# A change to a kernel

A Trainium2 kernel in Tile for eight cores. Each change is traced through the code before it is run; then its result is given, and at the end why.

## The inputs

From the reference program:

~~~python
D_MODEL = 2048
BATCH = 1
SEQ = 256
DEPTH = 1
RET_HEADS = 8
RET_DK = 128
RET_DV = 256
RET_CHUNK = 128
ROPE_BASE = 10000.0
SWA_Q_HEADS = 16
SWA_KV_HEADS = 4
SWA_HEAD_DIM = 64
SWA_WINDOW = 128
SWA_BLOCK = 128
D_FF = 5632
CONV_WIDTH = 3
RMS_EPS = 1e-6
RET_QK_W = RET_HEADS * RET_DK
RET_V_W = RET_HEADS * RET_DV
SWA_Q_W = SWA_Q_HEADS * SWA_HEAD_DIM
SWA_KV_W = SWA_KV_HEADS * SWA_HEAD_DIM
IN_WIDTHS = (RET_QK_W, RET_QK_W, RET_V_W, RET_V_W, SWA_Q_W, SWA_KV_W, SWA_KV_W, D_MODEL, D_MODEL)
IN_WIDTH = sum(IN_WIDTHS)
IN_SPLITS = tuple(int(s) for s in np.cumsum(IN_WIDTHS)[:-1])
kernel_name = "hybrid_retention_swa_sink_convffn"
_drawn_inputs = setup_float32
def setup_float32(seed: int = 0) -> dict:
    key = jax.random.key(0)
    ks = jax.random.split(key, 16)
    f = jnp.float32
    L = DEPTH
    def nrm(k, shape, scale):
        return jax.random.normal(k, shape, f) * scale
    return {
        "x": jax.random.normal(ks[0], (BATCH, SEQ, D_MODEL), f),
        "g_pre_mix": 1.0 + nrm(ks[1], (L, D_MODEL), 0.02),
        "w_in": nrm(ks[2], (L, D_MODEL, IN_WIDTH), D_MODEL ** -0.5),
        "w_ret_o": nrm(ks[3], (L, RET_V_W, D_MODEL), RET_V_W ** -0.5),
        "w_swa_o": nrm(ks[4], (L, SWA_Q_W, D_MODEL), SWA_Q_W ** -0.5),
        "w_out": nrm(ks[5], (L, D_MODEL, D_MODEL), D_MODEL ** -0.5),
        "swa_sinks": nrm(ks[6], (L, SWA_Q_HEADS), 0.5),
        "g_post_mix": 1.0 + nrm(ks[7], (L, D_MODEL), 0.02),
        "g_pre_ffn": 1.0 + nrm(ks[8], (L, D_MODEL), 0.02),
        "w_up": nrm(ks[9], (L, D_MODEL, 2 * D_FF), D_MODEL ** -0.5),
        "conv_w": nrm(ks[10], (L, CONV_WIDTH, 2 * D_FF), CONV_WIDTH ** -0.5),
        "conv_b": nrm(ks[11], (L, 2 * D_FF), 0.01),
        "w_down": nrm(ks[12], (L, D_FF, D_MODEL), D_FF ** -0.5),
        "g_post_ffn": 1.0 + nrm(ks[13], (L, D_MODEL), 0.02),
    }
def setup_float32(seed=0):
    import zlib
    import numpy as np
    out = dict(_drawn_inputs(seed))
    spreads = {}
    factors = {'swa_sinks': 5.094,
     'g_post_mix': 3.433,
     'g_pre_ffn': 3.452,
     'conv_b': 6.883,
     'g_post_ffn': 4.806}
    for name, (base, spread) in spreads.items():
        noise = np.random.default_rng([zlib.crc32(name.encode()), seed]).standard_normal(out[name].shape)
        drawn = base * np.exp(spread * noise) if base else spread * noise
        out[name] = __import__('jax').numpy.asarray(drawn.astype(out[name].dtype))
    for name, factor in factors.items():
        out[name] = (out[name] * factor).astype(out[name].dtype)
    return out
def setup_inputs():
    return {k: jnp.asarray(v).astype(jnp.bfloat16) for k, v in setup_float32(0).items()}
~~~

## The kernel

This version passes the check below.

~~~python
import ml_dtypes
import numpy as np
import concourse.bass as bass
from concourse import mybir
BF = mybir.dt.bfloat16
F32 = mybir.dt.float32
ACT = mybir.ActivationFunctionType
OP = mybir.AluOpType
AX = mybir.AxisListType
RG = [list(range(8))]
EPS = 1e-6
KT = 16
WAXES = ("core_a", "core_b", "hbm")
def input_shard_spec():
    return {
        "w_ret_o": (None, None, WAXES),
        "w_swa_o": (None, None, WAXES),
        "w_out": (None, WAXES, None),
        "w_down": (None, WAXES, None),
    }
def _tables():
    d = 128
    inv = 1.0 / (10000.0 ** (np.arange(0, d, 2, dtype=np.float64) / d))
    ang = np.arange(256, dtype=np.float64)[:, None] * inv[None, :]
    cos, sin = np.cos(ang).T, np.sin(ang).T
    trig = np.zeros((128, 2, 256), np.float32)
    trig[:64, 0], trig[64:, 0] = cos, cos
    trig[:64, 1], trig[64:, 1] = sin, -sin
    gam = 1.0 - 2.0 ** (-5.0 - np.arange(8, dtype=np.float64))
    k = np.arange(128)[:, None]
    q = np.arange(256)[None, :]
    rel = q - k
    dec = np.where(rel[None] >= 0, gam[:, None, None] ** np.maximum(rel, 0)[None], 0.0) * (128.0 ** -0.5)
    qi = np.arange(128)[:, None]
    kj = np.arange(128)[None, :]
    msk = np.zeros((128, 2, 128), np.float32)
    msk[:, 0] = np.where(kj > qi, 0.0, -1e30)
    msk[:, 1] = np.where(kj <= qi, 0.0, -1e30)
    ident = np.eye(128, dtype=np.float32)
    p = np.arange(128)
    blk = (p[:, None] // 8 == p[None, :] // 8).astype(np.float32) / 2048.0
    return trig.reshape(128, 512), dec.astype(np.float32), msk.reshape(128, 256), ident, blk
def kernel(tc, ins, outs):
    with (
        tc.sbuf_pool(name="wp", bufs=1) as wp,
        tc.sbuf_pool(name="sb", bufs=1) as sb,
        tc.sbuf_pool(name="tp", bufs=3) as tp,
        tc.psum_pool(name="ps", bufs=4) as pm,
        tc.psum_pool(name="pb", bufs=4) as pb,
    ):
        with tc.manual_schedule():
            _body(tc, ins, outs, wp, sb, tp, pm, pb)
def _body(tc, ins, outs, wp, sb, tp, pm, pb):
    nc = tc.nc
    x = ins["x"][0]
    w_in, w_up = ins["w_in"][0], ins["w_up"][0]
    w_ret_o, w_swa_o, w_out, w_down = (ins[n][0] for n in ("w_ret_o", "w_swa_o", "w_out", "w_down"))
    out = outs[0][0]
    V, S, T, G = nc.vector, nc.scalar, nc.tensor, nc.gpsimd
    trig_n, dec_n, msk_n, ident_n, blk_n = _tables()
    d_trig = nc.inline_tensor(trig_n, name="c_trig")
    d_dec = nc.inline_tensor(dec_n, name="c_dec")
    d_cst = nc.inline_tensor(np.concatenate([ident_n, blk_n], axis=1).astype(ml_dtypes.bfloat16), name="c_cst")
    d_msk = nc.inline_tensor(msk_n.astype(ml_dtypes.bfloat16), name="c_msk")
    def mm_ps(shape, dtype=F32):
        return pm.tile(shape, dtype, name="mm", tag="mm")
    def sbt(name, shape, dtype=BF, tag=None):
        return sb.tile(shape, dtype, name=name, tag=tag or name)
    def f256(name, shape=(128, 256)):
        return tp.tile(list(shape), F32, name=name, tag="f256", bufs=10)
    def b256(name):
        return tp.tile([128, 256], BF, name=name, tag="b256", bufs=5)
    xs = [sbt(f"x{h}", [128, 2048], tag=f"row{h}") for h in range(2)]
    cst = sbt("cst", [128, 256])
    grow = sbt("grow", [16, 128])
    msk = sbt("msk", [128, 256])
    trig = sbt("trig", [128, 2, 256], F32)
    idb = cst[:, 0:128]
    nc.sync.dma_start(out=xs[0][:], in_=x[0:128, :])
    nc.sync.dma_start(out=xs[1][:], in_=x[128:256, :])
    nc.scalar.dma_start(out=cst[:], in_=d_cst[:, :])
    nc.scalar.dma_start(out=grow[:], in_=ins["g_pre_mix"][0].rearrange("(k p) -> k p", p=128))
    nc.scalar.dma_start(out=trig[:], in_=d_trig[:, :].rearrange("p (t n) -> p t n", t=2))
    nc.scalar.dma_start(out=msk[:], in_=d_msk[:, :])
    ones = sbt("ones", [128, 128], F32)
    nhalf = sbt("nhalf", [128, 1], F32)
    sq0, sq1 = sbt("sq0", [128, 256]), sbt("sq1", [128, 256])
    V.memset(ones[:], 1.0)
    V.memset(nhalf[:], -0.5)
    V.memset(sq0[:], 0.0)
    V.memset(sq1[:], 0.0)
    e1 = [sbt(f"e1_{h}", [128, 8, 384]) for h in range(2)]
    r1 = [sbt(f"r1_{h}", [128, 8, 256]) for h in range(2)]
    h2 = [sbt(f"h2_{h}", [128, 8, 256]) for h in range(2)]
    r2 = [t[:, :, 0:256] for t in e1]
    yo = r1
    pidg = nc.gpsimd.partition_id()
    dec = sbt("dec", [128, 256], F32)
    snk = sbt("snk", [128, 2])
    pid = nc.sync.partition_id()
    chain = []
    def ld(out, in_, depth=2, after=()):
        d = nc.sync.dma_start(out=out, in_=in_)
        deps = [chain[-depth]] if depth and len(chain) >= depth else []
        for a in (*deps, *after):
            tc.add_manual_dep(d.ins, a.ins.name,
                              mybir.DependencyInfo(mybir.DependencyClass.Sync, mybir.DependencyReason.DATA),
                              reason="load order")
        chain.append(d)
        return d
    def cols(base, width, idx=None, k0=0, k1=KT):
        idx = pid if idx is None else idx
        return w_in[k0 * 128:k1 * 128, bass.ds(idx * width + base, width)].rearrange("(k p) c -> p k c", p=128)
    wa0 = wp.tile([128, KT, 512], BF, name="wa0", tag="wa0")
    wa1 = wp.tile([128, KT, 512], BF, name="wa1", tag="wa1")
    wa2 = wp.tile([128, KT, 512], BF, name="wa2", tag="wa2")
    wa3 = wp.tile([128, KT, 256], BF, name="wa3", tag="wa3")
    w_ro = wp.tile([128, 16, 256], BF, name="w_ro")
    w_so = wp.tile([128, 8, 256], BF, name="w_so")
    w_o = wp.tile([128, 2, 2048], BF, name="w_o")
    kvh = pid // 2
    w_k, w_q, w_sk, w_sq = (wa0[:, :, o:o + 128] for o in (0, 128, 256, 384))
    w_vs, w_g, w_gr, w_gs = wa1[:, :, 0:320], wa2[:, :, 0:256], wa2[:, :, 256:512], wa3[:]
    ld(w_k, cols(1024, 128), 0)
    ld(w_q, cols(0, 128), 0)
    ld(wa0[:, :, 256:320], cols(7168, 64, kvh), 0)
    ld(w_sq, cols(6144, 128))
    for k0 in (0, 8):
        ld(wa1[:, k0:k0 + 8, 0:256], cols(2048, 256, None, k0, k0 + 8))
    ld(wa1[:, :, 256:320], cols(7424, 64, kvh))
    for base, w in ((4096, w_g), (7680, w_gr), (9728, w_gs)):
        for k0 in (0, 8):
            ld(w[:, k0:k0 + 8, :], cols(base, 256, None, k0, k0 + 8))
    sd = nc.sync.dma_start
    crow = sbt("crow", [44, 128])
    consts = []
    def bcast_rows(name):
        t = sbt(name, [128, 256])
        g = ins[name][0].rearrange("(g c) -> g c", c=256)
        consts.append(lambda: sd(out=t[:], in_=g.partition_broadcast(16)))
        return t
    gpost, gpre, gpost2 = (bcast_rows(n) for n in ("g_post_mix", "g_pre_ffn", "g_post_ffn"))
    xr = [sbt(f"xr{h}", [128, 256]) for h in range(2)]
    for h in range(2):
        consts.append(lambda h=h: sd(out=xr[h][:], in_=x[bass.ds(pid * 16 + h * 128, 16), :].rearrange(
            "a (g c) -> a g c", g=8)))
    for src, nj, o in ((ins["conv_w"][0], 3, 0), (ins["conv_b"], 1, 33)):
        for s in range(2):
            r0 = o + s * 5 * nj
            consts.append(lambda src=src, nj=nj, s=s, r0=r0: sd(
                out=crow[r0:r0 + 5 * nj, :],
                in_=src[:, bass.ds(pid * 704 + 5632 * s, 640)].rearrange("j (b p) -> j b p", p=128)))
            r1_ = o + 10 * nj
            consts.append(lambda src=src, nj=nj, s=s, r0=r1_: sd(
                out=crow[r0:r0 + nj, s * 64:s * 64 + 64], in_=src[:, bass.ds(pid * 704 + 5632 * s + 640, 64)]))
    def some_consts(n):
        for _ in range(min(n, len(consts))):
            consts.pop(0)()
    for k0 in (0, 8):
        ld(w_ro[:, k0:k0 + 8, :], w_ret_o[k0 * 128:(k0 + 8) * 128, :].rearrange("(k p) c -> p k c", p=128))
        some_consts(2)
    ld(w_so[:], w_swa_o.rearrange("(k p) c -> p k c", p=128))
    some_consts(2)
    for kb in range(2):
        ld(w_o[:, kb, :], w_out[kb * 128:(kb + 1) * 128, :])
        some_consts(2)
    w_u = [None] * 3
    for i in range(3):
        c0 = (0, 256, 448)[i]
        t = wp.tile([128, KT, 512], BF, name=f"w_u{i}", tag=f"wa{(0, 2, 1)[i]}")
        for k0 in (0, 8):
            for s in range(2):
                ld(t[:, k0:k0 + 8, s * 256:s * 256 + 256],
                   w_up[k0 * 128:(k0 + 8) * 128, bass.ds(pid * 704 + (5632 * s + c0), 256)].rearrange(
                       "(k p) c -> p k c", p=128))
                some_consts(2)
        w_u[i] = t
    w_d = []
    for i in range(3):
        t = wp.tile([128, 2, 2048], BF, name=f"w_d{i}", tag="wa3" if i == 2 else f"w_d{i}")
        for j in range(2):
            kp = 64 if i == 2 and j == 1 else 128
            r0 = (2 * i + j) * 128
            ld(t[0:kp, j, :], w_down[r0:r0 + kp, :])
        w_d.append(t)
    hT = sbt("hT", [128, KT, 256])
    rbc = sbt("rbc", [128, 256], F32)
    trg = sbt("trg", [128, 2, 256], F32)
    gcol = sbt("gcol", [128, 16], F32)
    idf, blk = sbt("idf", [128, 128], F32), sbt("blk", [128, 128], F32)
    epsc = sbt("epsc", [128, 1], F32)
    rstd, rstdh, ssx = (sbt(n, [128, 2], F32) for n in ("rstd", "rstdh", "ssx"))
    snkf = sbt("snkf", [128, 2], F32)
    snd = [sbt(f"snd{h}", [128, 384]) for h in range(2)]
    s0, s1 = sbt("s0", [128, 256]), sbt("s1", [128, 128])
    vv = [sbt(f"vv{h}", [128, 256]) for h in range(2)]
    sv = [sbt(f"sv{h}", [128, 2, 64]) for h in range(2)]
    skT = sbt("skT", [128, 256])
    thg = [sbt(f"thg{n}", [128, 2, 2, 128], F32) for n in range(2)]
    def exch(cc, i, dst, src, **kw):
        inc = cc.remote_dma_broadcast_einops(dst, src, remote_sem=cc.sems[i], **kw)
        cc.wait_inc(cc.sems[i], inc, acquire=[dst])
    def allgather(cc, i, dst, src):
        exch(cc, i, dst[:], src[:], repeat="R p f -> S p R f")
    def scatter(cc, i, dst, src):
        exch(cc, i, dst[:], src[:].rearrange("p (g c) -> p g c", g=8), rearrange="R (S a) g c -> S (a g) R c")
    fillers = []
    def fill(n):
        while n > 0 and fillers:
            try:
                n -= next(fillers[0])
            except StopIteration:
                fillers.pop(0)
    def drain(g):
        for _ in g:
            pass
        if g in fillers:
            fillers.remove(g)
    def proj(w, lo, wd):
        p = mm_ps([128, wd])
        for k in range(KT):
            T.matmul(p[:], w[:, k, :], hT[:, k, lo:lo + wd], start=(k == 0), stop=(k == KT - 1))
        return p
    def gates(n, s):
        w = (w_gr, w_gs)[s]
        p = pb.tile([128, 2, 128], F32, name="gp", tag="big")
        for b in range(2):
            for k in range(KT):
                T.matmul(p[:, b, :], w[:, k, b * 128:(b + 1) * 128], hT[:, k, n * 128:(n + 1) * 128],
                         start=(k == 0), stop=(k == KT - 1))
                yield 1
        gt = f256("gt", (128, 2, 128))
        V.tensor_tensor(gt[:], p[:], rbc[:, n * 128:(n + 1) * 128].unsqueeze(1).to_broadcast([128, 2, 128]), OP.mult)
        S.activation(thg[n][:, s], gt[:], ACT.Tanh, scale=0.5)
        yield 0
    def rope_a(p):
        a, b = f256("rope_a"), f256("rope_b")
        V.tensor_tensor(a[:], p[:], trg[:, 0, :], OP.mult)
        V.tensor_tensor(b[0:64, :], p[64:128, :], trg[64:128, 1, :], OP.mult)
        V.tensor_tensor(b[64:128, :], p[0:64, :], trg[0:64, 1, :], OP.mult)
        return a, b
    def rope(p, name):
        a, b = rope_a(p)
        q = sbt(name, [128, 256])
        V.tensor_tensor(q[:], a[:], b[:], OP.add)
        return q
    sw = {}
    def swa_scores(n):
        nk = 128 * (n + 1)
        p = mm_ps([128, 2, 256])
        for j, sq in enumerate((sq0, sq1)):
            T.matmul(p[:, j, 0:nk], sq[:, n * 128:(n + 1) * 128], skT[:, 0:nk], start=True, stop=True)
        mk = msk[:, 256 - nk:256].unsqueeze(1).to_broadcast([128, 2, nk])
        sc = tp.tile([128, 2, 256], F32, name="sc", tag="sm", bufs=4)
        V.scalar_tensor_tensor(sc[:, :, 0:nk], p[:, :, 0:nk], 0.125, mk, OP.mult, OP.add)
        sw[n] = dict(nk=nk, sc=sc)
    def swa_max(n):
        s = sw[n]
        nk, sc = s["nk"], s["sc"]
        m, d, nm = (tp.tile([128, 2], F32, name=i) for i in ("m", "d", "nm"))
        V.tensor_reduce(m[:], sc[:, :, 0:nk], AX.X, OP.max)
        V.tensor_tensor(m[:], m[:], snkf[:], OP.max)
        V.tensor_scalar(nm[:], m[:], -1.0, None, OP.mult)
        V.tensor_tensor(d[:], snkf[:], m[:], OP.subtract)
        e = tp.tile([128, 2, 256], F32, name="e", tag="sm", bufs=4)
        sm, es = (tp.tile([128, 2], F32, name=i) for i in ("smx", "es"))
        for j in range(2):
            S.activation(e[:, j, 0:nk], sc[:, j, 0:nk], ACT.Exp, bias=nm[:, j:j + 1], accum_out=sm[:, j:j + 1])
        S.activation(es[:], d[:], ACT.Exp)
        s.update(e=e, sm=sm, es=es)
    def swa_norm(n):
        s = sw[n]
        nk, e, sm, es = s["nk"], s["e"], s["sm"], s["es"]
        V.tensor_tensor(sm[:], sm[:], es[:], OP.add)
        V.reciprocal(sm[:], sm[:])
        pp = tp.tile([128, 2, 256], BF, name="pp", tag="smb", bufs=4)
        for j in range(2):
            V.tensor_scalar(pp[:, j, 0:nk], e[:, j, 0:nk], sm[:, j:j + 1], None, OP.mult)
        s["pp"] = pp
    def swa_trans(n):
        pp = sw[n]["pp"]
        pt = mm_ps([128, 2, 2, 128], BF)
        for j in range(2):
            for c in range(n + 1):
                T.transpose(pt[:, j, c, :], pp[:, j, c * 128:(c + 1) * 128], idb)
        pT = tp.tile([128, 2, 2, 128], BF, name="pT", tag="smb", bufs=4)
        S.copy(pT[:, :, 0:n + 1, :], pt[:, :, 0:n + 1, :])
        sw[n]["pT"] = pT
    def swa_out(n):
        pT = sw[n]["pT"]
        po = mm_ps([128, 2, 128])
        for j in range(2):
            for c in range(n + 1):
                T.matmul(po[:, j, :], sv[c][:].rearrange("p a c -> p (a c)"), pT[:, j, c, :],
                         start=(c == 0), stop=(c == n))
        S.copy(snd[n][0:64, 256:384], po[0:64, 0, :])
        S.copy(snd[n][64:128, 256:384], po[64:128, 1, :])
    rt_ = {}
    def ret_gate(n):
        p = mm_ps([128, 256])
        for k in range(KT):
            T.matmul(p[:], hT[:, k, n * 128:(n + 1) * 128], w_g[:, k, :], start=(k == 0), stop=(k == KT - 1))
        th, g2 = f256("th"), f256("g2")
        S.activation(th[:], p[:], ACT.Tanh, scale=rstdh[:, n:n + 1])
        V.scalar_tensor_tensor(g2[:], th[:], 1.0, p[:], OP.add, OP.mult)
        rt_[n] = dict(g2=g2)
    def ret_out(n):
        po = mm_ps([128, 256])
        if n == 0:
            T.matmul(po[:], s0[:, 0:128], vv[0][:], start=True, stop=True)
        else:
            T.matmul(po[:], s0[:, 128:256], vv[0][:], start=True, stop=False)
            T.matmul(po[:], s1[:], vv[1][:], start=False, stop=True)
        ss = tp.tile([128, 1], F32, name="ss")
        jk = b256("jk")
        S.activation(jk[:], po[:], ACT.Square, accum_out=ss[:])
        V.tensor_scalar(ss[:], ss[:], 1.0 / 256, EPS, OP.mult, OP.add)
        G.tensor_tensor(ss[:], ss[:], nhalf[:], OP.pow)
        rt_[n].update(po=po, ss=ss)
    def ret_scale(n):
        r = rt_[n]
        ss = r["ss"]
        V.tensor_tensor(ss[:], ss[:], rstdh[:, n:n + 1], OP.mult)
        rt = b256("rt")
        V.scalar_tensor_tensor(rt[:], r["po"][:], ss[:], r["g2"][:], OP.mult, OP.mult)
        r["rt"] = rt
    def ret_trans(n):
        rt = rt_[n]["rt"]
        pt = mm_ps([128, 2, 128], BF)
        for c in range(2):
            T.transpose(pt[:, c, :], rt[:, c * 128:(c + 1) * 128], idb)
        V.tensor_copy(snd[n][:, 0:256], pt[:].rearrange("p a c -> p (a c)"))
    mxs = {}
    def mix_in(n):
        pr = mm_ps([128, 2, 128])
        for b in range(2):
            for k in range(16):
                T.matmul(pr[:, b, :], w_ro[:, k, b * 128:(b + 1) * 128],
                         e1[n][:, k // 2, (k % 2) * 128:(k % 2 + 1) * 128], start=(k == 0), stop=(k == 15))
        m1 = f256("m1", (128, 2, 128))
        V.scalar_tensor_tensor(m1[:], thg[n][:, 0], 1.0, pr[:], OP.add, OP.mult)
        psw = mm_ps([128, 2, 128])
        for b in range(2):
            for k in range(8):
                T.matmul(psw[:, b, :], w_so[:, k, b * 128:(b + 1) * 128],
                         e1[n][:, k, 256:384], start=(k == 0), stop=(k == 7))
        m2 = f256("m2", (128, 2, 128))
        V.scalar_tensor_tensor(m2[:], thg[n][:, 1], 1.0, psw[:], OP.add, OP.mult)
        mx = tp.tile([128, 2, 128], BF, name="mx", tag="b256", bufs=5)
        V.tensor_tensor(mx[:], m1[:], m2[:], OP.add)
        mxs[n] = mx
    def evict4(part, nb, pw, scale=None):
        o = part[:, nb * 512:(nb + 1) * 512]
        if nb % 2 == 0:
            if scale is None:
                S.copy(o, pw[:])
            else:
                S.activation(o, pw[:], ACT.Copy, scale=scale)
        elif scale is None:
            V.tensor_copy(o, pw[:])
        else:
            V.tensor_scalar(o, pw[:], scale, None, OP.mult)
    def mix_out(cc, n):
        mx = mxs[n]
        part = sbt(f"part{n}", [128, 2048], tag=f"row{n}")
        for nb in range(4):
            pw = pb.tile([128, 512], F32, name="big", tag="big")
            for kb in range(2):
                T.matmul(pw[:], mx[:, kb, :], w_o[:, kb, nb * 512:(nb + 1) * 512], start=(kb == 0), stop=(kb == 1))
            evict4(part, nb, pw, 0.5)
        scatter(cc, 2 + n, r1[n], part)
    def rowsum(src):
        py = mm_ps([128, 256])
        for r in range(8):
            T.matmul(py[:], idb, src[:, r, :], start=(r == 0), stop=(r == 7))
        return py
    def rowstat(src):
        jk = b256("jk2")
        ss = tp.tile([128, 1], F32, name="ss2")
        rs = tp.tile([128, 1], F32, name="rs2")
        S.activation(jk[:], src, ACT.Square, accum_out=ss[:])
        yield rs
        pss = mm_ps([128, 1])
        T.matmul(pss[:], blk[:], ss[:], start=True, stop=True)
        V.tensor_scalar(rs[:], pss[:], EPS, None, OP.add)
        G.tensor_tensor(rs[:], rs[:], nhalf[:], OP.pow)
        yield rs
    x2 = [sbt(f"x2_{n}", [128, 256], F32) for n in range(2)]
    def norm1(cc, n):
        py = rowsum(r1[n])
        st = rowstat(py[:])
        next(st)
        yield
        rs = next(st)
        yield
        t = f256("t1")
        V.scalar_tensor_tensor(t[:], py[:], rs[:], gpost[:], OP.mult, OP.mult)
        V.tensor_tensor(x2[n][:], t[:], xr[n][:], OP.add)
        st = rowstat(x2[n][:])
        next(st)
        yield
        rs = next(st)
        yield
        hh = b256("hh")
        V.scalar_tensor_tensor(hh[:], x2[n][:], rs[:], gpre[:], OP.mult, OP.mult)
        yield
        pt = mm_ps([128, 2, 128], BF)
        for c in range(2):
            T.transpose(pt[:, c, :], hh[:, c * 128:(c + 1) * 128], idb)
        s2 = sbt(f"s2_{n}", [128, 256])
        V.tensor_copy(s2[:].rearrange("p (b g a) -> p b g a", b=2, g=8), pt[:].rearrange("p b (a g) -> p b g a", g=8))
        allgather(cc, 4 + n, h2[n], s2)
        yield
    ust = sbt("us", [128, 11, 258], tag="us")
    us = [ust[:, b, :] for b in range(11)]
    aT = [sbt(f"aT{h}", [128, 6, 128]) for h in range(2)]
    cc_ = sbt("ccol", [128, 44], F32)
    def ccol(j, b):
        if b < 10:
            c = (j * 5 if j < 3 else 33) + b % 5 + (b // 5) * (15 if j < 3 else 5)
        else:
            c = 30 + j if j < 3 else 43
        return cc_[:, c:c + 1]
    def up_block(n, b):
        if b < 10:
            c = b % 5
            t = w_u[c // 2]
            o = (64 if c == 4 else (c % 2) * 128) + (b // 5) * 256
        else:
            t, o = w_u[2], 192
        p = pb.tile([128, 128], F32, name="up", tag="big")
        for k in range(KT):
            g, cb_ = k // 2, k % 2
            T.matmul(p[:], t[:, k, o:o + 128], h2[n][:, :, cb_ * 128 + g * 16:cb_ * 128 + g * 16 + 16],
                     start=(k == 0), stop=(k == KT - 1))
        o = n * 128
        S.copy(us[b][:, o + 2:o + 130], p[:])
        c0, c1, c2 = (tp.tile([128, 128], F32, name=i, tag="f128", bufs=12) for i in ("c0", "c1", "c2"))
        S.activation(c0[:], p[:], ACT.Identity, scale=ccol(2, b), bias=ccol(3, b))
        V.scalar_tensor_tensor(c1[:], us[b][:, o + 1:o + 129], ccol(1, b), c0[:], OP.mult, OP.add)
        V.scalar_tensor_tensor(c2[:], us[b][:, o:o + 128], ccol(0, b), c1[:], OP.mult, OP.add)
        return c2
    def up_pair(n, b):
        if b < 5:
            cg = up_block(n, b + 5)
            cv = up_block(n, b)
            ge = tp.tile([128, 128], F32, name="ge", tag="f128", bufs=12)
            S.activation(ge[:], cg[:], ACT.Gelu_apprx_tanh)
            V.tensor_tensor(aT[n][:, b, :], ge[:], cv[:], OP.mult)
        else:
            cm = up_block(n, 10)
            ge = tp.tile([128, 128], F32, name="ge", tag="f128", bufs=12)
            S.activation(ge[0:64, :], cm[64:128, :], ACT.Gelu_apprx_tanh)
            V.tensor_tensor(aT[n][0:64, 5, :], ge[0:64, :], cm[0:64, :], OP.mult)
    pds = {}
    def ffn_down(n, nb):
        if n not in pds:
            pds[n] = sbt(f"pard{n}", [128, 2048], tag=f"row{n}")
        pw = pb.tile([128, 512], F32, name="big", tag="big")
        for kb in range(6):
            kp = 128 if kb < 5 else 64
            T.matmul(pw[:], aT[n][0:kp, kb, :], w_d[kb // 2][0:kp, kb % 2, nb * 512:(nb + 1) * 512],
                     start=(kb == 0), stop=(kb == 5))
        evict4(pds[n], nb, pw)
    def norm2(c2_, n):
        py = rowsum(r2[n])
        st = rowstat(py[:])
        next(st)
        yield
        rs = next(st)
        yield
        t = f256("t1")
        V.scalar_tensor_tensor(t[:], py[:], rs[:], gpost2[:], OP.mult, OP.mult)
        o = sbt(f"o_{n}", [128, 256])
        V.tensor_tensor(o[:], t[:], x2[n][:], OP.add)
        allgather(c2_, 2 + n, yo[n], o)
        nc.sync.dma_start(
            out=out[n * 128:(n + 1) * 128, :].rearrange("(r a) (g c) -> (a g) r c", a=16, g=8), in_=yo[n][:])
        yield
    with tc.collective(replica_groups=RG, sems=6, shared_outs=[t[:] for t in (*e1, *r1, *h2)]) as cc:
        nc.gpsimd.dma_start(out=dec[:], in_=d_dec[bass.ds(pidg, 1), :, :].rearrange("o p n -> p (o n)"))
        nc.gpsimd.dma_start(out=snk[:], in_=ins["swa_sinks"][0, bass.ds(pidg * 2, 2)].partition_broadcast(128))
        V.tensor_copy(idf[:], cst[:, 0:128])
        junk = sbt("junk", [128, 2048], tag="us")
        def stat(h):
            V.tensor_scalar(rstd[:, h:h + 1], ssx[:, h:h + 1], 1.0 / 2048, EPS, OP.mult, OP.add)
            G.tensor_tensor(rstd[:, h:h + 1], rstd[:, h:h + 1], nhalf[:], OP.pow)
        for h in range(2):
            S.activation(junk[:], xs[h][:], ACT.Square, accum_out=ssx[:, h:h + 1])
        pts = {}
        for h in range(2):
            for kk in range(2):
                pt = (pm if h == 0 else pb).tile([128, 8, 128], BF, name="xt", tag="mm" if h == 0 else "big")
                for j in range(8):
                    k = kk * 8 + j
                    T.transpose(pt[:, j, :], xs[h][:, k * 128:(k + 1) * 128], idb)
                if h == 0 and kk == 0:
                    pg = mm_ps([128, 16], BF)
                    T.transpose(pg[:], grow[:], idb[0:16, 0:16])
                    V.tensor_copy(gcol[:], pg[:])
                V.tensor_tensor(hT[:, kk * 8:kk * 8 + 8, h * 128:(h + 1) * 128], pt[:],
                                gcol[:, kk * 8:kk * 8 + 8].unsqueeze(2).to_broadcast([128, 8, 128]), OP.mult)
                if h == 1:
                    stat(kk)
        pk = proj(w_k, 0, 256)
        for h in range(2):
            dg = tp.tile([128, 128], F32, name="dg", tag="f128", bufs=12)
            V.tensor_scalar(dg[:], idf[:], rstd[:, h:h + 1], None, OP.mult)
            pr_ = mm_ps([128, 128])
            T.matmul(pr_[:], ones[:], dg[:], start=True, stop=True)
            S.copy(rbc[:, h * 128:(h + 1) * 128], pr_[:])
        V.tensor_scalar(rstdh[:], rstd[:], 0.5, None, OP.mult)
        V.tensor_tensor(trg[:], trig[:], rbc[:].unsqueeze(1).to_broadcast([128, 2, 256]), OP.mult)
        kT = rope(pk, "kT")
        pq = proj(w_q, 0, 256)
        qT = rope(pq, "qT")
        V.tensor_copy(wa0[:, :, 320:384], wa0[:, :, 256:320])
        psk = proj(w_sk, 0, 256)
        V.tensor_tensor(skT[:], psk[:], rbc[:], OP.mult)
        psq = proj(w_sq, 0, 256)
        V.tensor_tensor(sq0[0:64, :], psq[0:64, :], rbc[0:64, :], OP.mult)
        V.tensor_tensor(sq1[64:128, :], psq[64:128, :], rbc[64:128, :], OP.mult)
        V.tensor_copy(snkf[:], snk[:])
        p = mm_ps([128, 256])
        T.matmul(p[:], kT[:, 0:128], qT[:], start=True, stop=True)
        V.tensor_tensor(s0[:], p[:], dec[:], OP.mult)
        p = mm_ps([128, 128])
        T.matmul(p[:], kT[:, 128:256], qT[:, 128:256], start=True, stop=True)
        V.tensor_tensor(s1[:], p[:], dec[:, 0:128], OP.mult)
        swa_scores(0)
        swa_scores(1)
        swa_max(0)
        swa_max(1)
        for h in range(2):
            p = pb.tile([128, 320], F32, name="vs", tag="big")
            for k in range(KT):
                T.matmul(p[:], hT[:, k, h * 128:(h + 1) * 128], w_vs[:, k, :], start=(k == 0), stop=(k == KT - 1))
            if h == 0:
                swa_norm(0)
            S.activation(vv[h][:], p[:, 0:256], ACT.Copy, scale=rstd[:, h:h + 1])
            V.tensor_scalar(sv[h][:], p[:, 256:320].unsqueeze(1).to_broadcast([128, 2, 64]), rstd[:, h:h + 1], None,
                            OP.mult)
        swa_norm(1)
        swa_trans(0)
        swa_trans(1)
        ret_gate(0)
        swa_out(0)
        ret_out(0)
        swa_out(1)
        ret_scale(0)
        ret_gate(1)
        ret_trans(0)
        allgather(cc, 0, e1[0], snd[0])
        ret_out(1)
        fillers += [gates(0, 0), gates(0, 1), gates(1, 0), gates(1, 1)]
        fill(28)
        ret_scale(1)
        ret_trans(1)
        allgather(cc, 1, e1[1], snd[1])
        fill(36)
        V.tensor_copy(blk[:], cst[:, 128:256])
        fill(12)
        mix_in(0)
        fill(16)
        mix_out(cc, 0)
        pc = mm_ps([128, 44], BF)
        T.transpose(pc[:], crow[:], idb[0:44, 0:44])
        V.tensor_copy(cc_[:], pc[:])
        V.memset(ust[:, :, 0:2], 0.0)
        fill(200)
        n1 = norm1(cc, 0)
        mix_in(1)
        next(n1)
        mix_out(cc, 1)
        for _ in n1:
            pass
        V.tensor_copy(w_u[2][:, :, 256:320], w_u[2][:, :, 448:512])
        n1 = norm1(cc, 1)
        up_pair(0, 0)
        next(n1)
        up_pair(0, 1)
        next(n1)
        next(n1)
        up_pair(0, 2)
        next(n1)
        next(n1)
        up_pair(0, 3)
        for _ in n1:
            pass
        up_pair(0, 4)
        up_pair(0, 5)
    with tc.collective(replica_groups=RG, sems=4, shared_outs=[t[:] for t in (*e1, *r1)]) as cc:
        for b in range(6):
            up_pair(1, b)
        for nb in range(4):
            ffn_down(0, nb)
        scatter(cc, 0, r2[0], pds[0])
        ffn_down(1, 0)
        ffn_down(1, 1)
        n2 = norm2(cc, 0)
        next(n2)
        ffn_down(1, 2)
        next(n2)
        ffn_down(1, 3)
        next(n2)
        scatter(cc, 1, r2[1], pds[1])
        for _ in norm2(cc, 1):
            pass
~~~

## The check

Each version is built for the chip and then run in the instruction-level simulator with its race detector on. The run must end, and the outputs must be finite and agree with the reference within bounds. A version can fail by a data race, a semaphore race, a deadlock, NaN or inf, wrong values, a read of memory that it has not written, or a refusal by the build. The simulator fills memory that was never written with NaN and refuses most reads of bytes that still belong to an earlier tile. Tile gives a tile its slot at its first write; tiles of one tag take their slots in the order in which the code first writes them, while other ready work may be reordered; a deadlock over slots is found when the kernel is built.

## Change 1, to the kernel above

~~~diff
--- before.py
+++ after.py
@@ -124,13 +124,11 @@
     ld(w_k, cols(1024, 128), 0)
     ld(w_q, cols(0, 128), 0)
     ld(wa0[:, :, 256:320], cols(7168, 64, kvh), 0)
-    ld(w_sq, cols(6144, 128))
-    for k0 in (0, 8):
-        ld(wa1[:, k0:k0 + 8, 0:256], cols(2048, 256, None, k0, k0 + 8))
-    ld(wa1[:, :, 256:320], cols(7424, 64, kvh))
-    for base, w in ((4096, w_g), (7680, w_gr), (9728, w_gs)):
+    ld(wa1[:, :, 256:320], cols(7424, 64, kvh), 3)
+    ld(w_sq, cols(6144, 128), 3)
+    for base, w in ((2048, wa1[:, :, 0:256]), (4096, w_g), (7680, w_gr), (9728, w_gs)):
         for k0 in (0, 8):
-            ld(w[:, k0:k0 + 8, :], cols(base, 256, None, k0, k0 + 8))
+            ld(w[:, k0:k0 + 8, :], cols(base, 256, None, k0, k0 + 8), 3 if base < 5000 else 2)
     sd = nc.sync.dma_start
     crow = sbt("crow", [44, 128])
     consts = []
@@ -158,37 +156,39 @@
             consts.pop(0)()
     for k0 in (0, 8):
         ld(w_ro[:, k0:k0 + 8, :], w_ret_o[k0 * 128:(k0 + 8) * 128, :].rearrange("(k p) c -> p k c", p=128))
-        some_consts(2)
     ld(w_so[:], w_swa_o.rearrange("(k p) c -> p k c", p=128))
-    some_consts(2)
     for kb in range(2):
         ld(w_o[:, kb, :], w_out[kb * 128:(kb + 1) * 128, :])
-        some_consts(2)
-    w_u = [None] * 3
-    for i in range(3):
-        c0 = (0, 256, 448)[i]
-        t = wp.tile([128, KT, 512], BF, name=f"w_u{i}", tag=f"wa{(0, 2, 1)[i]}")
-        for k0 in (0, 8):
-            for s in range(2):
-                ld(t[:, k0:k0 + 8, s * 256:s * 256 + 256],
-                   w_up[k0 * 128:(k0 + 8) * 128, bass.ds(pid * 704 + (5632 * s + c0), 256)].rearrange(
-                       "(k p) c -> p k c", p=128))
-                some_consts(2)
-        w_u[i] = t
-    w_d = []
-    for i in range(3):
-        t = wp.tile([128, 2, 2048], BF, name=f"w_d{i}", tag="wa3" if i == 2 else f"w_d{i}")
-        for j in range(2):
-            kp = 64 if i == 2 and j == 1 else 128
-            r0 = (2 * i + j) * 128
-            ld(t[0:kp, j, :], w_down[r0:r0 + kp, :])
-        w_d.append(t)
+    some_consts(5)
+    w_u, w_d = [None] * 3, [None] * 3
+    def ffn_loads():
+        for i in range(3):
+            c0 = (0, 256, 448)[i]
+            t = w_u[i] = wp.tile([128, KT, 512], BF, name=f"w_u{i}", tag=f"wa{(0, 2, 1)[i]}")
+            for k0 in (0, 8):
+                for s in range(2):
+                    yield lambda **kw: ld(
+                        t[:, k0:k0 + 8, s * 256:s * 256 + 256],
+                        w_up[k0 * 128:(k0 + 8) * 128, bass.ds(pid * 704 + (5632 * s + c0), 256)].rearrange(
+                            "(k p) c -> p k c", p=128), **kw)
+        for i in range(3):
+            t = w_d[i] = wp.tile([128, 2, 2048], BF, name=f"w_d{i}", tag="wa3" if i == 2 else f"w_d{i}")
+            for j in range(2):
+                kp = 64 if i == 2 and j == 1 else 128
+                r0 = (2 * i + j) * 128
+                yield lambda **kw: ld(t[0:kp, j, :], w_down[r0:r0 + kp, :], **kw)
+    ffn_ld = ffn_loads()
+    def load_more(n, after=()):
+        for i in range(n):
+            f = next(ffn_ld, None)
+            if f is not None:
+                f(after=after if i == 0 else ())
+                some_consts(1)
     hT = sbt("hT", [128, KT, 256])
     rbc = sbt("rbc", [128, 256], F32)
     trg = sbt("trg", [128, 2, 256], F32)
     gcol = sbt("gcol", [128, 16], F32)
     idf, blk = sbt("idf", [128, 128], F32), sbt("blk", [128, 128], F32)
-    epsc = sbt("epsc", [128, 1], F32)
     rstd, rstdh, ssx = (sbt(n, [128, 2], F32) for n in ("rstd", "rstdh", "ssx"))
     snkf = sbt("snkf", [128, 2], F32)
     snd = [sbt(f"snd{h}", [128, 384]) for h in range(2)]
@@ -228,11 +228,12 @@
             for k in range(KT):
                 T.matmul(p[:, b, :], w[:, k, b * 128:(b + 1) * 128], hT[:, k, n * 128:(n + 1) * 128],
                          start=(k == 0), stop=(k == KT - 1))
-                yield 1
+                if (b, k) != (1, KT - 1):
+                    yield 1
         gt = f256("gt", (128, 2, 128))
         V.tensor_tensor(gt[:], p[:], rbc[:, n * 128:(n + 1) * 128].unsqueeze(1).to_broadcast([128, 2, 128]), OP.mult)
         S.activation(thg[n][:, s], gt[:], ACT.Tanh, scale=0.5)
-        yield 0
+        yield 1
     def rope_a(p):
         a, b = f256("rope_a"), f256("rope_b")
         V.tensor_tensor(a[:], p[:], trg[:, 0, :], OP.mult)
@@ -303,7 +304,7 @@
         th, g2 = f256("th"), f256("g2")
         S.activation(th[:], p[:], ACT.Tanh, scale=rstdh[:, n:n + 1])
         V.scalar_tensor_tensor(g2[:], th[:], 1.0, p[:], OP.add, OP.mult)
-        rt_[n] = dict(g2=g2)
+        rt_.setdefault(n, {}).update(g2=g2)
     def ret_out(n):
         po = mm_ps([128, 256])
         if n == 0:
@@ -316,7 +317,7 @@
         S.activation(jk[:], po[:], ACT.Square, accum_out=ss[:])
         V.tensor_scalar(ss[:], ss[:], 1.0 / 256, EPS, OP.mult, OP.add)
         G.tensor_tensor(ss[:], ss[:], nhalf[:], OP.pow)
-        rt_[n].update(po=po, ss=ss)
+        rt_.setdefault(n, {}).update(po=po, ss=ss)
     def ret_scale(n):
         r = rt_[n]
         ss = r["ss"]
@@ -330,13 +331,14 @@
         for c in range(2):
             T.transpose(pt[:, c, :], rt[:, c * 128:(c + 1) * 128], idb)
         V.tensor_copy(snd[n][:, 0:256], pt[:].rearrange("p a c -> p (a c)"))
-    mxs = {}
+    mxs, marks = {}, {}
     def mix_in(n):
         pr = mm_ps([128, 2, 128])
         for b in range(2):
             for k in range(16):
                 T.matmul(pr[:, b, :], w_ro[:, k, b * 128:(b + 1) * 128],
                          e1[n][:, k // 2, (k % 2) * 128:(k % 2 + 1) * 128], start=(k == 0), stop=(k == 15))
+        yield
         m1 = f256("m1", (128, 2, 128))
         V.scalar_tensor_tensor(m1[:], thg[n][:, 0], 1.0, pr[:], OP.add, OP.mult)
         psw = mm_ps([128, 2, 128])
@@ -349,17 +351,12 @@
         mx = tp.tile([128, 2, 128], BF, name="mx", tag="b256", bufs=5)
         V.tensor_tensor(mx[:], m1[:], m2[:], OP.add)
         mxs[n] = mx
+        yield
     def evict4(part, nb, pw, scale=None):
         o = part[:, nb * 512:(nb + 1) * 512]
         if nb % 2 == 0:
-            if scale is None:
-                S.copy(o, pw[:])
-            else:
-                S.activation(o, pw[:], ACT.Copy, scale=scale)
-        elif scale is None:
-            V.tensor_copy(o, pw[:])
-        else:
-            V.tensor_scalar(o, pw[:], scale, None, OP.mult)
+            return S.copy(o, pw[:]) if scale is None else S.activation(o, pw[:], ACT.Copy, scale=scale)
+        return V.tensor_copy(o, pw[:]) if scale is None else V.tensor_scalar(o, pw[:], scale, None, OP.mult)
     def mix_out(cc, n):
         mx = mxs[n]
         part = sbt(f"part{n}", [128, 2048], tag=f"row{n}")
@@ -367,8 +364,11 @@
             pw = pb.tile([128, 512], F32, name="big", tag="big")
             for kb in range(2):
                 T.matmul(pw[:], mx[:, kb, :], w_o[:, kb, nb * 512:(nb + 1) * 512], start=(kb == 0), stop=(kb == 1))
-            evict4(part, nb, pw, 0.5)
+            last = evict4(part, nb, pw, 0.5)
+            yield
         scatter(cc, 2 + n, r1[n], part)
+        marks[f"rs{n}"] = last
+        yield
     def rowsum(src):
         py = mm_ps([128, 256])
         for r in range(8):
@@ -408,7 +408,7 @@
         for c in range(2):
             T.transpose(pt[:, c, :], hh[:, c * 128:(c + 1) * 128], idb)
         s2 = sbt(f"s2_{n}", [128, 256])
-        V.tensor_copy(s2[:].rearrange("p (b g a) -> p b g a", b=2, g=8), pt[:].rearrange("p b (a g) -> p b g a", g=8))
+        marks[f"ag{n}"] = V.tensor_copy(s2[:].rearrange("p (b g a) -> p b g a", b=2, g=8), pt[:].rearrange("p b (a g) -> p b g a", g=8))
         allgather(cc, 4 + n, h2[n], s2)
         yield
     ust = sbt("us", [128, 11, 258], tag="us")
@@ -440,18 +440,28 @@
         V.scalar_tensor_tensor(c1[:], us[b][:, o + 1:o + 129], ccol(1, b), c0[:], OP.mult, OP.add)
         V.scalar_tensor_tensor(c2[:], us[b][:, o:o + 128], ccol(0, b), c1[:], OP.mult, OP.add)
         return c2
-    def up_pair(n, b):
+    def up_gen(n, b):
+        m = 128 if b < 5 else 64
         if b < 5:
-            cg = up_block(n, b + 5)
-            cv = up_block(n, b)
-            ge = tp.tile([128, 128], F32, name="ge", tag="f128", bufs=12)
-            S.activation(ge[:], cg[:], ACT.Gelu_apprx_tanh)
-            V.tensor_tensor(aT[n][:, b, :], ge[:], cv[:], OP.mult)
+            cg = up_block(n, b + 5)[:]
+            yield
+            cv = up_block(n, b)[:]
         else:
             cm = up_block(n, 10)
-            ge = tp.tile([128, 128], F32, name="ge", tag="f128", bufs=12)
-            S.activation(ge[0:64, :], cm[64:128, :], ACT.Gelu_apprx_tanh)
-            V.tensor_tensor(aT[n][0:64, 5, :], ge[0:64, :], cm[0:64, :], OP.mult)
+            cv, cg = cm[0:64, :], cm[64:128, :]
+        ge = tp.tile([128, 128], F32, name="ge", tag="f128", bufs=12)
+        S.activation(ge[0:m, :], cg, ACT.Gelu_apprx_tanh)
+        V.tensor_tensor(aT[n][0:m, b, :], ge[0:m, :], cv, OP.mult)
+        yield
+    def up_pairs(n, *bs):
+        for b in bs:
+            yield from up_gen(n, b)
+    def run(g, n=99):
+        for _ in range(n):
+            try:
+                next(g)
+            except StopIteration:
+                return
     pds = {}
     def ffn_down(n, nb):
         if n not in pds:
@@ -511,98 +521,121 @@
             S.copy(rbc[:, h * 128:(h + 1) * 128], pr_[:])
         V.tensor_scalar(rstdh[:], rstd[:], 0.5, None, OP.mult)
         V.tensor_tensor(trg[:], trig[:], rbc[:].unsqueeze(1).to_broadcast([128, 2, 256]), OP.mult)
+        V.tensor_copy(snkf[:], snk[:])
         kT = rope(pk, "kT")
         pq = proj(w_q, 0, 256)
         qT = rope(pq, "qT")
-        V.tensor_copy(wa0[:, :, 320:384], wa0[:, :, 256:320])
-        psk = proj(w_sk, 0, 256)
-        V.tensor_tensor(skT[:], psk[:], rbc[:], OP.mult)
-        psq = proj(w_sq, 0, 256)
-        V.tensor_tensor(sq0[0:64, :], psq[0:64, :], rbc[0:64, :], OP.mult)
-        V.tensor_tensor(sq1[64:128, :], psq[64:128, :], rbc[64:128, :], OP.mult)
-        V.tensor_copy(snkf[:], snk[:])
+        psk = mm_ps([64, 256])
+        for k in range(KT):
+            T.matmul(psk[:], wa0[:, k, 256:320], hT[:, k, :], start=(k == 0), stop=(k == KT - 1))
+        V.tensor_tensor(skT[0:64, :], psk[:], rbc[0:64, :], OP.mult)
+        V.tensor_tensor(skT[64:128, :], psk[:], rbc[0:64, :], OP.mult)
         p = mm_ps([128, 256])
         T.matmul(p[:], kT[:, 0:128], qT[:], start=True, stop=True)
         V.tensor_tensor(s0[:], p[:], dec[:], OP.mult)
         p = mm_ps([128, 128])
         T.matmul(p[:], kT[:, 128:256], qT[:, 128:256], start=True, stop=True)
         V.tensor_tensor(s1[:], p[:], dec[:, 0:128], OP.mult)
-        swa_scores(0)
-        swa_scores(1)
-        swa_max(0)
-        swa_max(1)
-        for h in range(2):
+        psq = proj(w_sq, 0, 256)
+        V.tensor_tensor(sq0[0:64, :], psq[0:64, :], rbc[0:64, :], OP.mult)
+        V.tensor_tensor(sq1[64:128, :], psq[64:128, :], rbc[64:128, :], OP.mult)
+        def vs_gen(h):
             p = pb.tile([128, 320], F32, name="vs", tag="big")
             for k in range(KT):
                 T.matmul(p[:], hT[:, k, h * 128:(h + 1) * 128], w_vs[:, k, :], start=(k == 0), stop=(k == KT - 1))
-            if h == 0:
-                swa_norm(0)
+                if k == 7:
+                    yield
             S.activation(vv[h][:], p[:, 0:256], ACT.Copy, scale=rstd[:, h:h + 1])
             V.tensor_scalar(sv[h][:], p[:, 256:320].unsqueeze(1).to_broadcast([128, 2, 64]), rstd[:, h:h + 1], None,
                             OP.mult)
+            yield
+        vs0, vs1 = vs_gen(0), vs_gen(1)
+        next(vs0)
+        swa_scores(0)
+        swa_max(0)
+        next(vs1)
+        swa_scores(1)
+        swa_norm(0)
+        swa_max(1)
+        next(vs0)
+        swa_trans(0)
         swa_norm(1)
-        swa_trans(0)
+        ret_out(0)
+        next(vs1)
+        swa_out(0)
+        ret_gate(0)
+        ret_scale(0)
         swa_trans(1)
-        ret_gate(0)
-        swa_out(0)
-        ret_out(0)
+        ret_out(1)
         swa_out(1)
-        ret_scale(0)
-        ret_gate(1)
+        fillers += [gates(0, 0), gates(0, 1), gates(1, 0), gates(1, 1)]
+        fill(8)
         ret_trans(0)
         allgather(cc, 0, e1[0], snd[0])
-        ret_out(1)
-        fillers += [gates(0, 0), gates(0, 1), gates(1, 0), gates(1, 1)]
-        fill(28)
+        ret_gate(1)
         ret_scale(1)
+        fill(56)
+        V.tensor_copy(blk[:], cst[:, 128:256])
+        m0 = mix_in(0)
+        next(m0)
         ret_trans(1)
         allgather(cc, 1, e1[1], snd[1])
-        fill(36)
-        V.tensor_copy(blk[:], cst[:, 128:256])
-        fill(12)
-        mix_in(0)
+        next(m0)
         fill(16)
-        mix_out(cc, 0)
+        mo = mix_out(cc, 0)
+        load_more(1)
+        some_consts(99)
+        run(mo)
+        load_more(4, [marks["rs0"]])
+        fill(200)
+        n1 = norm1(cc, 0)
+        m0 = mix_in(1)
+        next(m0)
+        next(n1)
+        next(m0)
+        mo = mix_out(cc, 1)
+        next(n1)
+        next(mo)
+        next(mo)
+        next(n1)
+        run(mo)
+        next(n1)
         pc = mm_ps([128, 44], BF)
         T.transpose(pc[:], crow[:], idb[0:44, 0:44])
         V.tensor_copy(cc_[:], pc[:])
         V.memset(ust[:, :, 0:2], 0.0)
-        fill(200)
-        n1 = norm1(cc, 0)
-        mix_in(1)
-        next(n1)
-        mix_out(cc, 1)
-        for _ in n1:
-            pass
+        run(n1)
+        load_more(99, [marks["ag0"]])
         V.tensor_copy(w_u[2][:, :, 256:320], w_u[2][:, :, 448:512])
         n1 = norm1(cc, 1)
-        up_pair(0, 0)
-        next(n1)
-        up_pair(0, 1)
-        next(n1)
-        next(n1)
-        up_pair(0, 2)
-        next(n1)
-        next(n1)
-        up_pair(0, 3)
-        for _ in n1:
-            pass
-        up_pair(0, 4)
-        up_pair(0, 5)
+        u = up_pairs(0, 0, 1, 2, 3)
+        next(n1)
+        run(u, 1)
+        next(n1)
+        run(u, 2)
+        next(n1)
+        run(u, 1)
+        next(n1)
+        run(u, 1)
+        next(n1)
+        run(u, 1)
+        run(n1)
+        run(u)
     with tc.collective(replica_groups=RG, sems=4, shared_outs=[t[:] for t in (*e1, *r1)]) as cc:
-        for b in range(6):
-            up_pair(1, b)
+        run(up_pairs(1, 0, 1))
+        run(up_pairs(0, 4, 5))
+        run(up_pairs(1, 2, 3))
         for nb in range(4):
             ffn_down(0, nb)
         scatter(cc, 0, r2[0], pds[0])
+        run(up_pairs(1, 4, 5))
+        n2 = norm2(cc, 0)
         ffn_down(1, 0)
+        next(n2)
         ffn_down(1, 1)
-        n2 = norm2(cc, 0)
         next(n2)
         ffn_down(1, 2)
-        next(n2)
+        run(n2)
         ffn_down(1, 3)
-        next(n2)
         scatter(cc, 1, r2[1], pds[1])
-        for _ in norm2(cc, 1):
-            pass
+        run(norm2(cc, 1))
~~~

### Trace

1. Hunks in order.
 - Early loads reordered, depth argument 3 for some: `wa0`, `wa1`, `wa2`.
 - FFN loads become generator `ffn_loads` with `load_more`; constants issued by `some_consts`; `epsc` dropped. Tags `wa0`, `wa2`, `wa1`, `wa3`.
 - `gates` yields its last unit after the eviction.
 - `rt_` uses `setdefault`; `mix_in` and `mix_out` become generators; `marks` records two instructions.
 - `up_pair` becomes `up_gen`, `up_pairs`, `run`.
 - `psk` becomes `[64, 256]`; attention and retention are interleaved; `vs_gen` splits V at k = 7.
 - Both collective bodies are reordered, and some n = 0 up blocks move into the second.

2. Early loads. After three loads `chain` holds w_k, w_q and the key slice. The next, with depth 3, takes `chain[-3]`, which is w_k. The loop's first `w` is `wa1[:, :, 0:256]`, base 2048, halves k 0-7 and 8-15; columns 256:320 come from the `kvh` load. So `w_vs = wa1[:, :, 0:320]` is fully written. Columns 384:512 of `wa0` come from `w_sq`. Columns 320:384 now have no writer; is anything still reading them? `w_sk` is defined over 256:384, but its only user, `proj(w_sk, ...)`, is removed. The new matmul reads `wa0[:, k, 256:320]`.

3. Generator closures. Could `lambda **kw: ld(t[...])` see later values of `t`, `k0` or `s`? `load_more` calls `f(...)` directly after `next(ffn_ld, None)`, while the generator is suspended at that yield, so the values are current. There are 12 + 6 = 18 loads; the calls take 1, 4 and then 13. `w_u[2]` is set before `V.tensor_copy(w_u[2]...)`, which follows `load_more(99, ...)`.

4. Constants. There are 3 broadcasts, 2 `xr` and 8 `crow` pieces, 13 in all. `some_consts(5)` issues gpost, gpre, gpost2 and both `xr`. `load_more(1)` issues one and `some_consts(99)` seven. All of `crow` precedes `T.transpose(pc[:], crow[:], ...)`, and `cc_` precedes the first `up_block`.

5. Slot order of the weights. `load_more(1)` plus `load_more(4, ...)` covers four pieces of w_u0 and the first piece of w_u1, tag `wa2`. At that point the fill total is 8 + 56 + 16 = 80 of 128, so `gates(1, 0)` is half done and still has to read `w_gr` in `wa2`. Does the load wait for matmuls that come later in the code, and can that be a cycle? The SP queue stalls on that load until `fill(200)` finishes the gates. Those matmuls need `hT`, `w_gr`, `w_gs`, one `big` slot, and `rbc`, all produced earlier; they need nothing that SP issues after the stalled load. The scatter of `mix_out(cc, 0)` is issued before it. The wait ends. w_u2 takes `wa1`, whose last reader is `vs_gen`; w_d2 takes `wa3`, read last by `gates(1, 1)`, both earlier than `load_more(99)`.

6. The `after` edges. `marks["rs0"]` is the nb = 3 eviction, returned by `evict4` as the `V.tensor_scalar` result; `run(mo)` runs the generator to its end, so the key exists. `marks["ag0"]` is set in the last part of `norm1(cc, 0)`, within `run(n1)`. Both edges point backwards. That the vector call's result has `.ins` is taken from the same use with a DMA result; no printed line shows it for V.

7. Gate counts. b = 0 gives 16 yields, b = 1 gives 15, the end gives one: 32. `fill(8)` then `fill(56)` is 64, exactly `gates(0, 0)` and `gates(0, 1)`. The last unit is counted only after the Tanh is issued, so `thg[0]` is written on both halves before the second `next(m0)` reads it. `fill(200)` completes `thg[1]` before `mix_in(1)`.

8. Key projection. Out is 64 partitions, stationary 64 columns. `V.tensor_tensor(skT[64:128, :], psk[:], rbc[0:64, :], ...)` has both inputs at partition 0, one in PSUM and one in SBUF, and its output at 64. The Trainium skill's Vector engine page restricts pairs of SBUF inputs in different quadrants; here there is one SBUF input. `rbc` is equal on all partitions, because it comes from an all-ones matmul, so the value equals the former duplicated projection.

9. Retention and attention order. `vs0` halves: first `next` does k 0-7, second does k 8-15 and writes `vv[0]`, `sv[0]`; `ret_out(0)` and `swa_out(0)` follow it. `vs1` finishes before `ret_out(1)` and `swa_out(1)`. An open group in the `vs` bank meets `start=True` matmuls of other tiles: by the Trainium skill's PSUM page a first matmul clears bits only in its own bank, and each tile has its own. `ret_scale(0)` comes after `ret_out(0)` and `ret_gate(0)`, and `setdefault` keeps all three keys. `snd[0]` has columns 0:256 from `ret_trans(0)` and 256:384 from `swa_out(0)` before its allgather; `snd[1]` likewise.

10. PSUM slots, tag `mm`, four. With `po` of `ret_out(0)` held, `swa_out` and `ret_gate(0)` take one each and release it: peak two or three. With `po` of `ret_out(1)` held, `swa_out(1)`, `ret_trans(0)`, `ret_gate(1)` pass in turn. `pr` of `mix_in(0)` spans `ret_trans(1)`: two. In `mix_in(1)`: `pr`, `py`, then `psw`: three. Then `py` with `pss`. Tag `big`: vs0 and vs1 are two; later a half gate plus one `pw`. No tile's first write needs a fifth slot held by a later reader.

11. SBUF tags. `smb` takes pp0, pT0, pp1, pT1: four of four. `sm` takes sc0, e0, sc1, e1: four. `f128`, 12 buffers: a held `cg` plus three of the next block and `ge`. `b256`, five: rt0, jk, rt1, mx, at most three live.

12. Convolution halo. `up_block(1, b)` reads `us[b]` columns 128 and 129, written by `up_block(0, b)`. In the second collective, (1, 0, 1) uses blocks 5, 0, 6, 1, done by `run(u)` for n = 0. (0, 4, 5) writes 9, 4, 10 before (1, 4, 5) reads them; (1, 2, 3) uses 7, 2, 8, 3. Is any read early? None. n = 1 writes 130 upward, n = 0 reads up to 129. For b = 5 the operands match the former branch: `aT[n][0:64, 5, :]`.

13. Remote buffers. `up_pairs(0, 4, 5)` reads `h2[0]` inside the second collective, whose `shared_outs` omit `h2`, and no exchange there writes it. `r2` lies on `e1`, read last in `mix_in` in the first collective; `yo` lies on `r1`, read last in `norm1`. Semaphore indices stay distinct: 0 to 5, then 0, 2, 1, 3. The code of `cc` is not printed.

14. Tail. `aT[0]` is complete before `ffn_down(0, nb)`, `aT[1]` before `ffn_down(1, 0)`. `norm2(cc, 0)` gets two `next` and a `run`, all three parts. `scatter(cc, 1, ...)` follows all four evictions of `pds[1]`.

15. Weighing. No step left a fault. The riskiest access is the w_u1 piece placed before the remaining `w_gr` reads; `fill(200)`, needing nothing that SP issues after the stalled load, closes it, with Tile's release of `wa2` ordering the write. The halo is closed by the order of the `up_pairs` calls. Residual doubt lies in the unseen collective code and the `.ins` of vector results. The forecast is a pass.

Verdict before the run: it passes the check (chance of passing: 87 in 100).

### Result

The version passed the check.

## Why change 1 passed

A near version read memory that it had not written, or went out of bounds:

~~~text
concourse.bass_interp.WorkerFailure: Worker process crashed during simulation: 1 (exit code 1), 2 (exit code 1), 3 (exit code 1), 4 (exit code 1), 5 (exit code 1), 6 (exit code 1), 7 (exit code 1), 8 (exit code 1)
Worker 1 raised RuntimeError: Attempt to read data for sbuf tensor thg0_198 (id: 56) accessed memory that's uninitialized
(The other workers' errors are in this exception's `raised`, and on stderr.)
~~~

From that version to this one:

~~~diff
--- before.py
+++ after.py
@@ -229,9 +229,10 @@
                 T.matmul(p[:, b, :], w[:, k, b * 128:(b + 1) * 128], hT[:, k, n * 128:(n + 1) * 128],
                          start=(k == 0), stop=(k == KT - 1))
-                yield 1
+                if (b, k) != (1, KT - 1):
+                    yield 1
         gt = f256("gt", (128, 2, 128))
         V.tensor_tensor(gt[:], p[:], rbc[:, n * 128:(n + 1) * 128].unsqueeze(1).to_broadcast([128, 2, 128]), OP.mult)
         S.activation(thg[n][:, s], gt[:], ACT.Tanh, scale=0.5)
-        yield 0
+        yield 1
     def rope_a(p):
         a, b = f256("rope_a"), f256("rope_b")
@@ -584,4 +585,5 @@
         mo = mix_out(cc, 0)
         load_more(1)
+        some_consts(99)
         run(mo)
         load_more(4, [marks["rs0"]])
~~~

The weak place is `fill(56)` followed by `m0 = mix_in(0)`. With `fill(8)` it spends 64 units, exactly two gate generators. `next(m0)` a second time reads `thg[n][:, 0]` and `thg[n][:, 1]` for n = 0.

In this version `gates` gives 16 + 15 units for matmuls and a last `yield 1` after `S.activation(thg[n][:, s], ...)`. 64 units therefore include both Tanh writes. The near version gave 32 units for the matmuls and `yield 0` after the Tanh. Unit 64 was the last matmul of `gates(0, 1)`; `fill` stopped at n = 0, so that Tanh was issued only by `fill(16)`, after the read. The message names `thg0_198` as uninitialized, which fits `thg[0][:, 1]`. The starting kernel had the same yields, but `fill(28)`, `fill(36)` and `fill(12)` spent 76 units before `mix_in(0)`.

The added `some_consts(99)` closes a later hole of the same kind. Without it 5 + 1 + 4 = 10 of 13 constants are issued before `T.transpose(pc[:], crow[:], ...)`, leaving three `conv_b` pieces unwritten. That failure was not run, since the first one came earlier.

The deciding rule comes from the code (`while n > 0`) and the check's ban on unwritten reads, shown by the message.

On a chip. No chip run of this version is shown, and a pass in the simulator leaves that open.

The trace in hindsight. Step 7 decided it: it counted 16, 15 and one, summed 8 and 56 to 64, and saw the Tanh issued before the last unit. Step 4 closed the `crow` pieces with 5, 1 and 7. Step 15 ranked the w_u1 load as riskiest, whereas the near version broke at the gates.

One false number: step 12, "n = 0 reads up to 129"; `us[b][:, o + 1:o + 129]` ends at column 128, and the conclusion stands. Step 1's "two instructions" for `marks` counts only the two that are read, `rs0` and `ag0`; the code sets four keys, `rs0`, `rs1`, `ag0` and `ag1`, and nothing turns on it.

Step 6 left open `.ins` on vector results, and step 13 rested on the unprinted collective code; the pass settles both for the build and the simulator only.

To carry over. When interleaved work is metered by generator yields, count whether the budget before a reader reaches the instruction that writes its operand, since a zero-cost final yield leaves that write unissued when the budget ends exactly there. Where deferred loads are popped by count, sum the pops made before the first reader.
